# A change to a kernel

A Trainium2 kernel in Tile. Each change is traced through the code before it is run; then its result is given, and at the end why.

## The inputs

From the reference program:

~~~python
D_MODEL = 1024
BATCH = 1
SEQ = 256
DEPTH = 1
CONV_DIM = 512
CONV_WIDTH = 3
NSA_HEADS = 8
NSA_KV_GROUPS = 2
NSA_HPG = NSA_HEADS // NSA_KV_GROUPS
NSA_HEAD_DIM = 64
NSA_DIM = NSA_HEADS * NSA_HEAD_DIM
CMP_LEN = 32
CMP_STRIDE = 16
CMP_HIDDEN = 256
SLC_LEN = 64
SLC_TOPN = 8
SLC_FORCE_BONUS = 1e6
WINDOW = 512
NSA_QBLOCK = 64
GDN_HEADS = 4
GDN_HEAD_DIM = 128
GDN_DIM = GDN_HEADS * GDN_HEAD_DIM
GDN_CONV = 4
GDN_CHUNK = 64
N_BRANCH = 3
BRANCH_DIM = 512
IN_SPLITS = (3 * CONV_DIM, NSA_DIM, 6 * NSA_KV_GROUPS * NSA_HEAD_DIM, 3 * NSA_HEADS, 3 * GDN_DIM, GDN_DIM, GDN_HEADS, GDN_HEADS)
D_IN = 3 * CONV_DIM + NSA_DIM + 6 * NSA_KV_GROUPS * NSA_HEAD_DIM + 3 * NSA_HEADS + 4 * GDN_DIM + 2 * GDN_HEADS
MOE_GROUPS = 4
EXPERTS_PER_GROUP = 8
N_EXPERTS = MOE_GROUPS * EXPERTS_PER_GROUP
TOPK_IN_GROUP = 2
EXPERT_FF = 512
MOE_BLOCK = 256
RMS_EPS = 1e-6
NEG_INF = -1e30
DEPTH_2 = 4
N_MIXERS = 4
N_A = (DEPTH_2 + 3) // 4
N_B = (DEPTH_2 + 2) // 4
N_D = DEPTH_2 // 4
def setup_inputs(seed=0):
    out = dict(first_inputs(seed))
    for name, value in second_inputs(seed + 1).items():
        if name != "x":
            out[name + "_2"] = value
    return out
def setup_inputs(seed=0):
    import zlib
    import numpy as np
    out = dict(_drawn_inputs(seed))
    spreads = {}
    factors = {'nsa_qk_gain': 5.988,
     'cmp_pe': 8.0,
     'gdn_out_gain': 4.898,
     'b_gate': 8.0,
     'b_router_group': 5.395,
     'b_router_expert': 4.738,
     'ada_b_2': 5.105,
     'mlstm_norm_2': 8.0,
     'swa_sinks_2': 8.0,
     'hgrn_lower_bounds_2': 6.007,
     'hgrn_norm_2': 8.0,
     'diff_norm_2': 8.0}
    for name, (base, spread) in spreads.items():
        noise = np.random.default_rng([zlib.crc32(name.encode()), seed]).standard_normal(out[name].shape)
        drawn = base * np.exp(spread * noise) if base else spread * noise
        out[name] = __import__('jax').numpy.asarray(drawn.astype(out[name].dtype))
    for name, factor in factors.items():
        out[name] = (out[name] * factor).astype(out[name].dtype)
    return out
~~~

## The kernel

This version passes the check below. Parts that the changes do not touch are left out, as marked.

~~~python
import math
from contextlib import ExitStack
import numpy as np
import concourse.bass as bass
import concourse.tile as tile
from concourse import mybir
F32 = mybir.dt.float32
F32R = mybir.dt.float32r
BF16 = mybir.dt.bfloat16
I32 = mybir.dt.int32
AF = mybir.ActivationFunctionType
ALU = mybir.AluOpType
AX = mybir.AxisListType
PSUM = bass.MemoryType.PSUM
D = 1024
FFN = 2816
NFC = FFN // 256
# ... lines 18 to 35 left out
class Cols:
    def __init__(self):
        self.at, self.parts, self.n = {}, [], 0
    def add(self, name, a):
        self.at[name] = (self.n, a.shape[1])
# ... lines 41 to 110 left out
        same = (q // (2 * b)) == (f32 // (2 * b))
# ... lines 112 to 114 left out
        same = (p // (2 * b)) == (f // (2 * b))
# ... lines 116 to 141 left out
def pack(I):
    import ml_dtypes
    I = {k: np.asarray(v) for k, v in I.items()}
    A = {"x": I["x"].reshape(2, 128, D).transpose(1, 0, 2)}
# ... lines 146 to 150 left out
    at = {"cv": cv.at, "rv": rv.at, "cf": cf.at, "cb": cb.at, "cn": cn.at}
# ... lines 152 to 158 left out
    cols = [2840 + np.arange(1536),
# ... lines 160 to 178 left out
    A["cw2"] = np.concatenate([_kc(np.concatenate([w2[k], w2[k]], 1)).reshape(128, 256) for k in range(2)], 1)
    A["wr"] = _kc(np.concatenate([I["w_router_group"][0], I["w_router_expert"][0]], 1)).reshape(128, 288)
    eg, eu, ed = I["w_expert_gate"][0], I["w_expert_up"][0], I["w_expert_down"][0]
    n = 32
    gu = np.stack([eg, eu], 1).reshape(n, 2, 2, 4, 128, 512).transpose(0, 1, 2, 4, 3, 5).reshape(n, 4, 128, 2048)
    dn = ed.reshape(n, 2, 2, 128, D).transpose(0, 1, 3, 2, 4).reshape(n, 2, 128, 2048)
    A["we"] = np.concatenate([gu, dn], 1).reshape(16, 2, 6, 128, 2048).transpose(0, 2, 1, 3, 4).reshape(192, 128, 2048)
    ada = []
    for i in range(4):
        for s in range(2):
            ada.append(_blocks(I["ada_w_2"][i, s], 4, 512))
    A["ada"] = np.concatenate(ada, 0)
    ffn = []
    for i in range(4):
        wi, wo = I["ffn_w_in_2"][i], I["ffn_w_out_2"][i]
        g, u, d = _pieces(wi[:, :FFN], 256), _pieces(wi[:, FFN:], 256), _rows(wo, 2)
        ffn.append(np.stack([g, u, d], 1).reshape(-1, 128, 2048))
# ... lines 196 to 205 stand in the diff
    A["sw"] = _pieces(I["swa_w_in_2"][0][:, np.concatenate([sp, np.arange(1024, 1280)])], 256)
    A["swo"] = _rows(I["swa_w_out_2"][0][sp], 2)
    A["hw"] = _pieces(I["hgrn_w_in_2"][0], 256)
    A["hwo"] = _rows(I["hgrn_w_out_2"][0], 2)
    A["dw"] = _pieces(I["diff_w_in_2"][0], 256)
# ... lines 211 to 227 stand in the diff
            nc.sync.dma_start(out=self.x[:, 0], in_=A["x"][:, 0])
        self.const("cf", F32)
        if "x" in A:
            nc.sync.dma_start(out=self.x[:, 1], in_=A["x"][:, 1])
        self.const("cv", F32)
        self.ident = self.c("cf", "ident")
        self.ones = self.cst.tile([128, 128], F32, name="ones")
        nc.vector.memset(self.ones, 1.0)
        k = self.cst.tile([128, 8], F32, name="kc")
        self.K = {}
        for j, v in enumerate((-0.5, 1e-6, 4e-6, 512e-6, 0.5 * math.log(1.0 / 128))):
            nc.vector.memset(k[:, j:j + 1], v)
            self.K[v] = k[:, j:j + 1]
        self.flip = 0
    def late_consts(self):
        nc = self.nc
        n = self.A["rv"].shape[1]
        self.T["rv"] = self.cst.tile([128, n], F32, name="rv")
        nc.sync.dma_start(out=self.T["rv"], in_=self.A["rv"].to_broadcast([128, n]))
        self.const("cb", BF16)
        self.cond = self.cst.tile([128, 8, 32], F32, name="cond")
        nc.gpsimd.memset(self.cond, 0.0)
        cs = self.cst.tile([128, 8], F32, name="condt")
# ... lines 251 to 257 stand in the diff
        self.T[n] = t
    def pool(self, ctx, name, bufs, **kw):
        return ctx.enter_context(self.tc.tile_pool(name=name, bufs=bufs, reuse_waits="tile", **kw))
    def c(self, t, name):
        o, n = self.at[t][name]
        return self.T[t][:, o:o + n]
    def bank(self, tag="b"):
        return self.ps.tile([128, 512], F32, name="ps" + tag, tag=tag, bufs={"a": 2, "b": 3, "c": 3}[tag])
# ... lines 266 to 268 left out
    def copy(self, out, in_, scale=None):
        nc = self.nc
        self.flip ^= 1
        if self.flip:
            nc.scalar.activation(out, in_, AF.Copy, scale=1.0 if scale is None else scale)
        elif scale is None:
            nc.vector.tensor_copy(out, in_)
        else:
            nc.vector.tensor_scalar(out, in_, scale, None, op0=ALU.mult)
    def rpow(self, out, in_, scale, eps, n):
        nc = self.nc
# ... lines 280 to 285 stand in the diff
            t = self.next_slot()
        self.nc.sync.dma_start(out=t, in_=self.A[name][i])
        return t
    def next_slot(self):
        self.turn ^= 1
        return self.slot("raw" if self.turn or not self.both else "raw2")
    def slot(self, tag):
        return self.ring.tile([128, 2048], F32, name=tag, tag=tag, bufs=4)
    def split_into(self, raw, hi, lo):
# ... lines 295 to 302 stand in the diff
            lo = self.wsp.tile([128, 1024], F32R, name="wlo", tag="wlo")
            self.split_into(raw[:, p * 1024:(p + 1) * 1024], hi, lo)
            w.append((hi, lo))
        return w
    @staticmethod
    def kview(w, k, n, a=0, b=None):
        per = 1024 // n
        o = (k % per) * n
        return [t[:, o + a:o + (n if b is None else b)] for t in w[k // per]]
    def mm3(self, out, l, r, start, stop):
        mm = self.nc.tensor.matmul
        mm(out, l[0], r[0], start=start, stop=False)
        mm(out, l[0], r[1], start=False, stop=False)
        mm(out, l[1], r[0], start=False, stop=stop)
    def sl(self, p, *ix):
        return tuple(t[ix] for t in p)
    def gemm_s(self, w, h):
        ps = self.bank()
        for m in range(2):
            for k in range(8):
                self.mm3(ps[:, m * 256:(m + 1) * 256], self.kview(w, k, 256, m * 128, (m + 1) * 128),
                         [t[:, k, :] for t in h], k == 0, k == 7)
        return ps.rearrange("p (m n) -> p m n", m=2)
    def gemm_m(self, w, h):
        ps = self.bank()
        for i in range(2):
            for k in range(8):
# ... lines 330 to 339 stand in the diff
        loops = [(k, i, f) for k in range(2) for i in range(2) for f in range(2)]
        if last:
            loops.sort(key=lambda a: a[1:])
        for k, i, f in loops:
            self.mm3(acc[i][f], [t[:, i * 128:(i + 1) * 128] for t in ch[k]],
                     self.kview(w, k, D, f * 512, (f + 1) * 512), first and k == 0, last and k == 1)
# ... lines 346 to 349 left out
    def put_halves(self, hl, f, gp=False):
        self.nc.scalar.activation(hl[0], f, AF.Copy)
        (self.nc.gpsimd if gp else self.nc.vector).tensor_tensor(hl[1], f, hl[0].bitcast(F32), ALU.subtract)
    def cols(self, t, z, a, c, hl, tags, keep=None):
        nc = self.nc
        banks = [self.bank(g).rearrange("p (k n) -> p k n", k=4) for g in tags]
        r = slice(t * 128, t * 128 + 128)
        for k in range(8):
            nc.tensor.transpose(banks[k // 4][:, k % 4], z[:, k * 128:(k + 1) * 128], self.ident)
        for q in range(2):
            ks = slice(4 * q, 4 * q + 4)
            f = keep[:, ks, r] if keep is not None else self.small.tile([128, 4, 128], F32, name="hf", tag="hf")
            for k in range(4):
                ps, ak = banks[q][:, k], a[:, 4 * q + k:4 * q + k + 1]
                ck = None if c is None else c[:, 4 * q + k:4 * q + k + 1]
                if k % 2 and c is None:
                    nc.scalar.activation(f[:, k], ps, AF.Copy, scale=ak)
                elif k % 2:
                    nc.scalar.activation(f[:, k], ps, AF.Identity, scale=ak, bias=ck)
                elif c is None:
                    nc.vector.tensor_scalar(f[:, k], ps, ak, None, op0=ALU.mult)
# ... lines 371 to 378 stand in the diff
    def rms_cols(self, x, z, scr, a, hl, tags, keep=None):
        nc = self.nc
        ss = self.small.tile([128, 2], F32, name="ss")
        rs = self.small.tile([128, 2], F32, name="rs")
        for i in range(2):
            s, r = ss[:, i:i + 1], rs[:, i:i + 1]
            nc.scalar.activation(scr, x[:, i], AF.Square, accum_out=s)
            self.rpow(r, s, 1.0 / D, 1e-6, 1)
            nc.vector.tensor_scalar(z[:, i], x[:, i], r, None, op0=ALU.mult)
            self.cols(i, z[:, i], a, None, hl, tags[i], keep)
    def small_proj(self, P, w, n, h, **kw):
        nc = self.nc
        ps = self.bank("c")[:n, :256]
# ... lines 392 to 397 left out
        for i in range(2):
            nc.tensor.transpose(pt[:, i], u[:, i * 128:(i + 1) * 128], self.ident[:n, :n])
        return pt
    def transposed(self, pairs):
        for out, in_ in pairs:
            self.nc.tensor.transpose(out, in_, self.ident)
    def mixer1(self):
        nc, A, c = self.nc, self.A, self.c
# ... lines 406 to 423 stand in the diff
                wk = lambda k: wc[:, k * 12 + ch:k * 12 + ch + 1]
                u, y, th = ps[:, m], P.tile([128, 256], F32, name="cy", tag="w1k", bufs=4), P.tile([128, 256], F32, name="cth", tag="w1k", bufs=4)
                nc.scalar.activation(y, u, AF.Copy, scale=wk(3))
                for s in (1, 2, 3):
                    nc.vector.scalar_tensor_tensor(y[:, s:], u[:, :256 - s], wk(3 - s), y[:, s:], op0=ALU.mult, op1=ALU.add)
                last = nc.scalar.activation(th, y, AF.Tanh, scale=0.5)
# ... lines 430 to 433 left out
        self.put_halves(swh, sw)
        ps = self.small_proj(P, swh, 32, h, tag="w1k", bufs=4)
# ... lines 436 to 442 left out
        rb = lambda n, k: c("rv", n).unsqueeze(1).to_broadcast([128, 2, k])
# ... lines 444 to 455 left out
        ps = self.gemm_s(self.weights("w1", 8), h)
        self.head_norm64(P, ps, kT, [c("cv", "qk_gain")[:, j:j + 1] for j in (2, 3)])
        vr = P.tile([128, 2, 256], F32, name="vr")
        ps = self.gemm_m(self.weights("w1", 9), h)
        self.copy(vr, ps)
        B = []
        for kvi in range(2):
            ps = self.gemm_s(self.weights("w1", 10 + kvi), h)
            Bt = P.tile([128, 16, 2, 16], F32, name=f"cB{kvi}", tag="p4", bufs=2)
# ... lines 465 to 533 left out
        acc = self.out_proj("wout", 0, 4, lambda k: [t[:, k] for t in mh])
        for i in range(2):
            for f in range(2):
                sl = slice(f * 512, (f + 1) * 512)
# ... lines 538 to 542 left out
        nc.scalar.activation(out, out, AF.Exp, scale=-1.0)
# ... lines 544 to 559 left out
    def rsqrt_cols(self, out, ps, scale, eps, after=None):
        nc = self.nc
        with self.tc.issue_after(self.ln_table(after).ins) if after is not None else ExitStack():
            nc.scalar.activation(out, ps, AF.Ln, scale=scale, bias=self.K[eps])
        nc.scalar.activation(out, out, AF.Exp, scale=-0.5)
    def head_norm64(self, P, ps, out, gain):
        nc = self.nc
        sq = P.tile([128, 2, 256], F32, name="hsq", tag="w2p", bufs=2)
# ... lines 568 to 570 left out
        rs = P.tile([128, 2, 256], F32, name="hrs", tag="w2p", bufs=2)
# ... lines 572 to 574 left out
    def compress(self, P, P2, B):
# ... lines 576 to 601 left out
        ps = self.bank("c")[:, :32]
# ... lines 603 to 606 left out
        sq = P.tile([128, 32], F32, name="ksq", tag="w1k", bufs=4)
        nc.vector.tensor_tensor(sq, kr, kr, ALU.mult)
        ps = self.bank("c")[:, :32]
        nc.tensor.matmul(ps, self.ones, sq, start=True, stop=True)
# ... lines 611 to 618 left out
        ps = self.bank("c")[:, :128]
# ... lines 620 to 627 left out
    def delta_rule(self, P, P2, G, beta, g, last):
# ... lines 629 to 634 left out
        for j in range(4):
            sq = P.tile([128, 512], F32, name="hsq", tag="w2g", bufs=2)
# ... lines 637 to 640 left out
            rs = P.tile([128, 512], F32, name="hrs", tag="w2g", bufs=2)
# ... lines 642 to 645 left out
        ps = self.bank("a")[:, :8]
# ... lines 647 to 663 left out
        nc.scalar.activation(E, E, AF.Exp, scale=-1.0)
# ... lines 665 to 667 left out
        be = P.tile([128, 4], F32, name="be")
# ... lines 669 to 673 left out
        at = big[2]
# ... lines 675 to 678 left out
        for i in range(2):
            sl = slice(i * 128, (i + 1) * 128)
# ... lines 681 to 694 left out
        for i in range(2):
            sl = slice(i * 128, (i + 1) * 128)
# ... lines 697 to 704 left out
        ps = self.bank("a").rearrange("p (h n) -> p h n", h=4)
# ... lines 706 to 709 left out
        ps = self.bank("a").rearrange("p (h n) -> p h n", h=4)
# ... lines 711 to 714 left out
        ps = self.bank("a").rearrange("p (h n) -> p h n", h=4)
# ... lines 716 to 719 left out
        ps = self.bank("a").rearrange("p (h n) -> p h n", h=4)
# ... lines 721 to 723 left out
        ps = self.bank("a").rearrange("p (h n) -> p h n", h=4)
# ... lines 725 to 739 left out
    def delta_out(self, P, o, h):
        nc, c = self.nc, self.c
        for j in range(2):
            pz = self.gemm_s(self.weights("w1", 12 + j), h)
            oj = o[:, 2 * j:2 * j + 2]
            sq = P.tile([128, 2, 256], F32, name="hsq", tag="w2g", bufs=2)
# ... lines 746 to 748 left out
            rs = P.tile([128, 2, 256], F32, name="hrs", tag="w2g", bufs=2)
# ... lines 750 to 768 left out
        mm = nc.tensor.matmul
# ... lines 770 to 813 left out
    def nsa(self, P, P2, qT, kT, vr, kc, vblk, ng):
        nc, c = self.nc, self.c
        y = qT
        mm = nc.tensor.matmul
        for i in range(2):
# ... lines 819 to 844 left out
            for br in range(2):
                for gi in range(2):
# ... lines 847 to 860 left out
                    for hh in range(4):
                        nc.scalar.activation(p4[:, hh, :nk * 128], p4[:, hh, :nk * 128], AF.Exp, bias=mx[:, hh:hh + 1],
                                             scale=2.0 ** -(4 * gi + hh + 1), accum_out=sm[:, hh:hh + 1])
# ... lines 864 to 878 left out
    def route(self, P, h, wr):
# ... lines 880 to 888 left out
        ps = self.bank()[:, :72].rearrange("p (i n) -> p i n", i=2)
        for i in range(2):
            nc.tensor.matmul(ps[:, i], lt[:, i * 128:(i + 1) * 128], c("cf", "eye64")[:, :36], start=True, stop=True)
        T = lambda name, *s: P.tile([128, *s], F32, name=name)
        V = nc.vector
        bc = lambda a, *s: a.to_broadcast([128, *s])
        bre = bc(c("rv", "b_re").unsqueeze(1), 2, 32)
        lg, le = T("lg", 2, 4), T("le", 2, 32)
# ... lines 897 to 943 left out
        gate, asg = T("gate", 2, 32), T("asg", 2, 32)
# ... lines 945 to 951 left out
        mm = nc.tensor.matmul
        ps = self.bank()[:, :96].rearrange("p (i n) -> p i n", i=3)
# ... lines 954 to 969 left out
        return rank, gate, ni
    def experts(self, P2, hrow, rank, gate):
        nc, c = self.nc, self.c
        mm = nc.tensor.matmul
# ... lines 974 to 980 stand in the diff
                for e in range(2):
# ... lines 982 to 984 left out
                    nc.vector.tensor_scalar(pg[:, i, s], io, r, gate[:, i, 2 * q + e:2 * q + e + 1], op0=ALU.is_equal, op1=ALU.mult)
# ... lines 986 to 988 left out
            nc.scalar.activation(ct, ps, AF.Copy)
# ... lines 990 to 1014 left out
            yd = P2.tile([128, D], F32, name="yd")
            py = [self.bank(), self.bank()]
            for d in range(2):
                for k in range(2):
                    for f in range(2):
                        for e in range(2):
                            w = W[8 + 2 * d + e].rearrange("p (k n) -> p k n", n=D)
# ... lines 1022 to 1025 left out
            for i in range(2):
                for f in range(2):
                    mm(acc[i][f], ct[:, i * 128:(i + 1) * 128], yd[:, f * 512:(f + 1) * 512], start=q == 0, stop=q == 15)
        for i in range(2):
            for f in range(2):
                sl = self.x[:, i, f * 512:(f + 1) * 512]
                nc.vector.tensor_tensor(sl, acc[i][f], sl, ALU.add)
# ... lines 1033 to 1039 stand in the diff
        nc.gpsimd.dma_start(out=wr.rearrange("p k n -> p (k n)"), in_=A["wr"])
        gn = P.tile([128, D], F32, name="gn")
        nc.gpsimd.dma_start(out=gn, in_=A["rb"][24:25].to_broadcast([128, D]))
        h = self.act.tile([128, 2, D], F32, name="hrow", tag="xl")
        hT = self.act.tile([128, 8, 256], F32, name="hT", tag="xh")
        self.rms_cols(self.x, h, P2.tile([128, D], F32, name="sqs", tag="yd"), c("cv", "norm_ffn"), None, ("cc", "bb"), hT)
        for i in range(2):
            nc.gpsimd.tensor_tensor(h[:, i], h[:, i], gn, ALU.mult)
        rank, gate, ni = self.route(P, hT, wr)
# ... lines 1049 to 1078 stand in the diff
            for k in range(4):
                mm(pc[:, k:k + 1], t[:, k * 128:(k + 1) * 128], self.ones[:, 0:1], start=True, stop=True)
            o = sc[:, 4 * n:4 * n + 4]
            nc.vector.scalar_tensor_tensor(o, pc, 0.0 if n < 2 else 1.0, c("cv", f"adab{i}{s}")[:, 4 * n:4 * n + 4],
                                           op0=ALU.add, op1=ALU.add)
        def row():
            g = self.ada[i, s][2][:, (n - 4) * 512:(n - 3) * 512]
            pb = self.bank(tag)
            mm(pb, self.ones, t, start=True, stop=True)
            nc.vector.scalar_tensor_tensor(g, pb, 1.0, g, op0=ALU.add, op1=ALU.add)
        return columns if n < 4 else row
    def modulation(self, i, s, lo=0, hi=6, tag="b", second=False):
        late = None
        for n in range(lo, hi):
            f = self.mod_slice(i, s, n, tag, second)
            if late is not None:
                late()
            late = f
        late()
    def norm_add(self, i, s, acc, nxt, tags=("bb", "bc")):
# ... lines 1099 to 1130 stand in the diff
                late = nl
                if t == 0:
                    a1, sh = self.ada[nxt][:2]
                    ac = P.tile([128, 2, 8], F32, name="lnac")
                    nc.vector.tensor_tensor(ac[:, 0], g, a1, ALU.mult)
# ... lines 1136 to 1145 stand in the diff
                    e = nc.gpsimd if nxt is not None or t == 0 else nc.vector
                    e.tensor_tensor(self.x[:, t, sl], r[:, t, sl], lg[:, sl], ALU.mult)
                    e.tensor_tensor(self.x[:, t, sl], self.x[:, t, sl], lb[:, sl], ALU.add)
                    if nxt is not None:
                        nc.scalar.activation(self.x[:, t, sl], self.x[:, t, sl], AF.Copy, scale=ALPHA)
                    elif "out" in A:
                        nc.sync.dma_start(out=A["out"][:, t, sl], in_=self.x[:, t, sl])
        ctx.close()
        return h
    def first_input(self):
        a1, sh = self.ada[0, 0][:2]
# ... lines 1157 to 1160 left out
    def alpha(self):
        for t in range(2):
            self.nc.scalar.activation(self.x[:, t], self.x[:, t], AF.Copy, scale=ALPHA)
    def ffn(self, i, h):
        nc = self.nc
        acc = self.accs()
        pend = None
        with ExitStack() as ctx:
            P = self.pool(ctx, "ffn", 3)
# ... lines 1170 to 1176 stand in the diff
                    a = P.tile([128, 2, 256], F32, name="fa")
                    nc.scalar.activation(a, pg, AF.Silu)
                    pu = self.gemm_s(self.weights("ffn", b + 1), h)
                    if late is not None:
                        late()
                    nc.vector.tensor_tensor(a, pu, a, ALU.mult)
                    fh = [P.tile([128, 2, 256], F32R, name="fah"), P.tile([128, 2, 256], F32R, name="fal")]
# ... lines 1184 to 1194 stand in the diff
            h = self.norm_add(i, 0, acc, (i, 1), ("cc", "bb"))
            acc = self.ffn(i, h)
            h = self.norm_add(i, 1, acc, (i + 1, 0) if i < 3 else None)
    def mlstm(self, h):
        nc, tc, c = self.nc, self.tc, self.c
        mm = nc.tensor.matmul
# ... lines 1201 to 1212 stand in the diff
        nf = P.tile([128, 2, 4], F32, name="nf")
        nc.vector.tensor_scalar(nf, gt[:, :, 4:8], -1.0, None, op0=ALU.mult)
# ... lines 1215 to 1226 left out
        for i in range(2):
            nc.tensor.transpose(pI[:, i * 128:(i + 1) * 128], gt[:, i, 0:4], self.ident)
        Bt = P.tile([4, 256], F32, name="Bt")
        nc.vector.tensor_copy(Bt, pB)
        a = P.tile([4, 256], F32, name="at")
        nc.vector.tensor_tensor(a, pI, Bt, ALU.subtract)
        M = P.tile([4, 256], F32, name="M0", tag="Mt", bufs=2)
        nc.vector.tensor_scalar(M, a, 0.0, None, op0=ALU.max)
        s = 1
        while s < 256:
            M2 = P.tile([4, 256], F32, name="M1", tag="Mt", bufs=2)
            nc.vector.tensor_copy(M2[:, :s], M[:, :s])
            nc.vector.tensor_tensor(M2[:, s:], M[:, s:], M[:, :256 - s], ALU.max)
            M, s = M2, 2 * s
        nc.vector.tensor_tensor(Bt, Bt, M, ALU.add)
        pa = self.bank("a")[:, :8].rearrange("p (i n) -> p i n", i=2)
        for i in range(2):
            nc.tensor.transpose(pa[:, i], a[:, i * 128:(i + 1) * 128], self.ident[:4, :4])
# ... lines 1245 to 1247 left out
        Mb = P.tile([128, 4, 256], F32, name="Mb")
# ... lines 1249 to 1259 stand in the diff
            self.copy(qk[:, 2 * j:2 * j + 2], self.gemm_s(self.weights("mw", j), h))
# ... lines 1261 to 1263 left out
        le = c("cb", "le").unsqueeze(1).to_broadcast([128, 2, 128])
        def project(hh):
            v = P.tile([128, 2, 256], F32, name="mv", bufs=2)
            self.copy(v, self.gemm_m(self.weights("mw", 4 + hh), h))
            ps = self.gemm_s(self.weights("mw", 8 + hh), h)
            o2 = P.tile([128, 2, 256], F32, name="mo", bufs=2)
            nc.scalar.activation(o2, ps, AF.Tanh, scale=0.5)
# ... lines 1271 to 1274 left out
        def head(hh, v, o2):
            q, k = qk[:, hh], qk[:, 4 + hh]
            W = P2.tile([128, 384], F32, name="W")
            nc.vector.tensor_scalar(W[:, :256], Mb[:, hh], ar[:, 0, hh:hh + 1], 0.0, op0=ALU.subtract, op1=ALU.max)
            nc.vector.tensor_scalar(W[:, 256:], Mb[:, hh, 128:], ar[:, 1, hh:hh + 1], 0.0, op0=ALU.subtract, op1=ALU.max)
# ... lines 1280 to 1288 left out
            for out, l in ((pd, None), (pn[:, 0], 0), (pn[:, 1], 1)):
                lv = lambda i: self.ones if l is None else v[:, i, l * 128:(l + 1) * 128]
                mm(out, lv(0), W[:, :256], start=True, stop=False)
                mm(out[:, 128:], lv(1), W[:, 256:], start=False, stop=True)
# ... lines 1293 to 1297 left out
            nc.vector.tensor_tensor(hv, pn, d.unsqueeze(1).to_broadcast([128, 2, 256]), ALU.mult)
            sq = P2.tile([128, 2, 256], F32, name="msq")
            nc.scalar.activation(sq, hv, AF.Square)
            ps = self.bank("c")[:, :256]
            for m in range(2):
                mm(ps, self.ones, sq[:, m], start=m == 0, stop=m == 1)
            self.rsqrt_cols(d, ps, 1.0 / 256, 1e-6)
            nc.vector.tensor_tensor(hv, hv, d.unsqueeze(1).to_broadcast([128, 2, 256]), ALU.mult)
            nc.vector.tensor_tensor(hv, hv, o2, ALU.mult)
            self.put_halves([t[:, 2 * hh:2 * hh + 2] for t in y], hv)
        vo = project(0)
        for hh in range(4):
            head(hh, *vo)
# ... lines 1311 to 1317 stand in the diff
        nc, c = self.nc, self.c
        V = nc.vector
        P = self.cst
# ... lines 1321 to 1325 left out
        V.tensor_tensor(an, pf.unsqueeze(2).to_broadcast([128, 2, 8]), c("cf", "inv").unsqueeze(1).to_broadcast([128, 2, 8]), ALU.mult)
        k = P.tile([128, 2, 8], F32, name="rk_")
        MAGIC = 1.5 * 2.0 ** 23
        V.tensor_scalar(k, an, float(np.float32(1.0 / (2 * math.pi))), MAGIC, op0=ALU.mult, op1=ALU.add)
        V.tensor_scalar(k, k, MAGIC, None, op0=ALU.subtract)
# ... lines 1331 to 1347 left out
        V = self.nc.vector
# ... lines 1349 to 1360 left out
    def swa(self, h):
        nc, c = self.nc, self.c
        mm = nc.tensor.matmul
        V = nc.vector
        ctx = ExitStack()
        P = self.pool(ctx, "sw", 1)
        P2 = self.pool(ctx, "swb", 2)
# ... lines 1368 to 1385 left out
        def softmax(j, i, qT):
            W = (i + 1) * 128
# ... lines 1388 to 1418 left out
        def finish(j, yps):
            t = P2.tile([128, 2, 256], F32, name="yt")
            V.tensor_copy(t.rearrange("p a (i n) -> p a i n", i=2), yps.rearrange("p i a n -> p a i n"))
            self.put_halves([u[:, 2 * j:2 * j + 2] for u in y], t, gp=True)
# ... lines 1423 to 1428 left out
        late, nq = None, prepare(0)
        for j in range(4):
# ... lines 1431 to 1434 left out
            if late is not None:
                attend(j - 1, late)
            ps.append(softmax(j, 1, qT))
# ... lines 1438 to 1444 stand in the diff
        nc, c = self.nc, self.c
        mm = nc.tensor.matmul
        V = nc.vector
        ctx = ExitStack()
        P = self.pool(ctx, "df", 1)
        P2 = self.pool(ctx, "dfb", 2)
# ... lines 1451 to 1461 left out
        gn = P.tile([128, 1], F32, name="dgn")
        V.tensor_scalar(gn, c("cv", "dnorm"), 1.0 - LAM_INIT, None, op0=ALU.mult)
# ... lines 1464 to 1478 left out
        def softmax(i, qT, kT):
            W = (i + 1) * 128
# ... lines 1481 to 1483 left out
            for g in range(2):
# ... lines 1485 to 1488 left out
                for a in range(2):
                    k = 2 * a + g
                    V.tensor_tensor_reduce(p4[:, k, :W], ps[:, a, :W], mask, 1.0, 2 * NEG, ALU.add, ALU.max, mx[:, k:k + 1])
            V.tensor_scalar(mx, mx, -1.0, None, op0=ALU.mult)
            for k in range(4):
                nc.scalar.activation(p4[:, k, :W], p4[:, k, :W], AF.Exp, bias=mx[:, k:k + 1], accum_out=sm[:, k:k + 1])
            V.reciprocal(sm, sm)
            V.tensor_tensor(sm[:, 1::2], sm[:, 1::2], nl.to_broadcast([128, 2]), ALU.mult)
            for a in range(2):
                p0, p1 = p4[:, 2 * a, :W], p4[:, 2 * a + 1, :W]
# ... lines 1499 to 1501 left out
        def attend(j, ps, v):
            yps = self.bank("a").rearrange("p (a n) -> p a n", a=2)
            for i in range(2):
# ... lines 1505 to 1507 left out
                self.copy(pts[:, :, :i + 1], pt[:, :, :i + 1])
# ... lines 1509 to 1522 stand in the diff
            qT, kT, v = nx
# ... lines 1524 to 1526 left out
            if late is not None:
                attend(j - 1, *late)
            ps.append(softmax(1, qT, kT))
# ... lines 1530 to 1536 stand in the diff
        nc, tc, c = self.nc, self.tc, self.c
        mm = nc.tensor.matmul
        V = nc.vector
        ctx = ExitStack()
        P = self.pool(ctx, "hg", 1)
        P2 = self.pool(ctx, "hgb", 2)
        lb4 = P.tile([128, 4, 8], F32, name="lb4")
        hl = c("cv", "hlb").rearrange("p (j n) -> p j n", j=4)
        m = P.tile([128, 8], F32, name="lbm")
        V.tensor_tensor(m, hl[:, 0], hl[:, 1], ALU.max)
        for j in (2, 3):
            V.tensor_tensor(m, m, hl[:, j], ALU.max)
        V.tensor_tensor(lb4, hl, m.unsqueeze(1).to_broadcast([128, 4, 8]), ALU.subtract)
        nc.scalar.activation(lb4, lb4, AF.Exp)
        lb = P.tile([128, 8], F32, name="lb")
        V.tensor_tensor(lb, lb4[:, 1], lb4[:, 2], ALU.add)
        V.tensor_tensor(m, lb4[:, 0], lb4[:, 3], ALU.add)
        V.tensor_tensor(m, m, lb, ALU.add)
        V.reciprocal(m, m)
        V.tensor_tensor(lb, lb, m, ALU.mult)
        c1, nc1, c0 = (P.tile([128, 8], F32, name=n) for n in ("lc1", "lnc1", "lc0"))
# ... lines 1558 to 1564 stand in the diff
            for j in (2 * k, 2 * k + 1):
                ps = self.gemm_s(self.weights("hw", 4 + j), h)
                for m in range(2):
                    hh = 2 * j + m
                    th = P2.tile([128, 256], F32, name="hth")
                    nc.scalar.activation(th, ps[:, m], AF.Tanh, scale=0.5)
                    V.tensor_scalar(Fl[k][:, hh % 4], th, c1[:, hh:hh + 1], c0[:, hh:hh + 1], op0=ALU.mult, op1=ALU.add)
                    V.tensor_scalar(Kx[k][:, hh % 4], th, nc1[:, hh:hh + 1], c1[:, hh:hh + 1], op0=ALU.mult, op1=ALU.add)
            for j in (2 * k, 2 * k + 1):
                self.copy(Q[k][:, 2 * (j % 2):2 * (j % 2) + 2], self.gemm_s(self.weights("hw", j), h))
        def scores(k):
            q, kk, f = Q[k], Kx[k], Fl[k]
# ... lines 1577 to 1636 left out
        ins = []
# ... lines 1638 to 1648 left out
        for j in range(4):
            v, sg = ins[j]
# ... lines 1651 to 1659 left out
            nc.scalar.activation(o, ps, AF.Copy)
            sq = P2.tile([128, 2, 256], F32, name="hsq")
            nc.scalar.activation(sq, ps, AF.Square)
            ps = self.bank("c").rearrange("p (h n) -> p h n", h=2)
            mm(ps, self.ones, sq, start=True, stop=True)
            self.rsqrt_cols(sq, ps, 1.0 / 128, 1e-6)
            V.tensor_tensor(o, o, sq, ALU.mult)
            for m in range(2):
                hh = 2 * j + m
# ... lines 1669 to 1675 stand in the diff
    import concourse.bacc as bacc
    from concourse.bass_utils import run_bass_kernel_spmd
    arrays, at = pack(inputs)
    arrays = {f"in_{k}": v for k, v in arrays.items()}
    nc = bacc.Bacc("TRN2", target_bir_lowering=False, num_devices=1)
    A = {}
    for k, a in arrays.items():
        A[k[3:]] = nc.dram_tensor(k, a.shape, mybir.dt.from_np(a.dtype), kind="ExternalInput").ap()
    out = nc.dram_tensor("out_0", (128, 2, D), F32, kind="ExternalOutput").ap()
    with tile.TileContext(nc) as tc, ExitStack() as ctx:
        k = Kernel(ctx, tc, A, at)
# ... lines 1687 to 1689 left out
        k.second()
    r = run_bass_kernel_spmd(nc, [arrays], core_ids=[0])
    y = np.asarray(r.results[0]["out_0"])
    return np.ascontiguousarray(y.transpose(1, 0, 2)).reshape(1, 256, D)
~~~

## The check

Each version is built for the chip and then run in the instruction-level simulator with its race detector on. The run must end, and the outputs must be finite and agree with the reference within bounds. A version can fail by a data race, a semaphore race, a deadlock, NaN or inf, wrong values, a read of memory that it has not written, or a refusal by the build. The simulator fills memory that was never written with NaN and refuses most reads of bytes that still belong to an earlier tile. Tile gives a tile its slot at its first write; tiles of one tag take their slots in the order in which the code first writes them, while other ready work may be reordered; a deadlock over slots is found when the kernel is built.

## Change 1, to the kernel above

~~~diff
--- before.py
+++ after.py
@@ -196,10 +196,6 @@
     A["ffn"] = np.concatenate(ffn, 0)
     m = I["mlstm_w_in_2"][0]
     A["mw"] = _pieces(m[:, :3072], 256)
-    sel = np.zeros((4, 4, 128), np.float32)
-    for h in range(4):
-        sel[h, h] = 1
-    A["sel"] = sel.reshape(4, 512)
     A["mws"] = _kc(m[:, 3072:]).reshape(128, 64)
     A["mwo"] = _rows(I["mlstm_w_out_2"][0], 2)
     sp = np.concatenate([h * 64 + np.arange(64) for c in range(8) for h in (c, 8 + c)])
@@ -211,17 +207,16 @@
     A["dwo"] = _rows(I["diff_w_out_2"][0], 2)
     return {k: np.ascontiguousarray(v) for k, v in A.items()}, at
 class Kernel:
-    def __init__(self, ctx, tc, A, at, ring=8):
-        self.tc, self.nc, self.A, self.at, self.ring_n = tc, tc.nc, A, at, ring
+    def __init__(self, ctx, tc, A, at):
+        self.tc, self.nc, self.A, self.at, self.ctx = tc, tc.nc, A, at, ctx
         nc = self.nc
         self.cst = self.pool(ctx, "cst", 1)
-        self.wsp = self.pool(ctx, "wsp", 3)
         self.act = self.pool(ctx, "act", 1)
         self.small = self.pool(ctx, "small", 2)
         self.ps = self.pool(ctx, "ps", 4, space=PSUM)
         self.ring = self.pool(ctx, "ring", 4)
-        self.mod = self.pool(ctx, "mod", 2)
         self.both, self.turn = True, 0
+        self.ada, self.early = {}, {}
         self.x = self.cst.tile([128, 2, D], F32, name="xrow")
         self.T = {}
         if "x" in A:
@@ -251,7 +246,9 @@
         nc.scalar.activation(cs, self.c("cv", "c"), AF.Tanh, scale=0.5)
         nc.vector.tensor_scalar(cs, cs, 0.5, 0.5, op0=ALU.mult, op1=ALU.add)
         nc.vector.tensor_tensor(self.cond[:, :, 0], cs, self.c("cv", "c"), ALU.mult)
-        self.ada = {}
+        self.mws = self.cst.tile([128, 64], F32, name="mws")
+        if "mws" in self.A:
+            nc.sync.dma_start(out=self.mws, in_=self.A["mws"])
     def const(self, n, dt, pool=None):
         t = (pool or self.cst).tile([128, self.A[n].shape[1]], dt, name=n)
         self.nc.sync.dma_start(out=t, in_=self.A[n])
@@ -280,6 +277,8 @@
         nc.vector.tensor_scalar(out, in_, scale, eps, op0=ALU.mult, op1=ALU.add)
         return nc.gpsimd.tensor_tensor(out, out, self.K[-0.5].to_broadcast([128, n]), ALU.pow)
     def load(self, name, i, second=False):
+        if (name, i) in self.early:
+            return self.early.pop((name, i))
         if second:
             t = self.ring2.tile([128, 2048], F32, name="raw", tag="raw")
         else:
@@ -295,8 +294,11 @@
         nc = self.nc
         nc.scalar.activation(hi, raw, AF.Copy)
         nc.vector.tensor_tensor(lo, raw, hi.bitcast(F32), ALU.subtract)
-    def weights(self, name, i, raw=None):
-        raw = raw or self.load(name, i)
+    def weights(self, name, i, gate=None):
+        raw = self.load(name, i)
+        if gate is not None:
+            r = raw.rearrange("p (k n) -> p k n", k=2)
+            self.nc.gpsimd.tensor_tensor(r, r, gate.unsqueeze(1).to_broadcast([128, 2, D]), ALU.mult)
         w = []
         for p in range(2):
             hi = self.wsp.tile([128, 1024], F32R, name="whi", tag="whi")
@@ -330,10 +332,10 @@
                 self.mm3(ps[:, i * 256:(i + 1) * 256], [t[:, k, i * 128:(i + 1) * 128] for t in h],
                          self.kview(w, k, 256), k == 0, k == 7)
         return ps.rearrange("p (m n) -> p m n", m=2)
-    def out_proj(self, name, i0, n, chunks):
+    def out_proj(self, name, i0, n, chunks, gate=None):
         acc = self.accs("bbba")
         for j in range(n):
-            w = self.weights(name, i0 + j)
+            w = self.weights(name, i0 + j, gate)
             self.down(acc, w, [chunks(2 * j), chunks(2 * j + 1)], j == 0, j == n - 1)
         return acc
     def down(self, acc, w, ch, first, last):
@@ -371,8 +373,9 @@
                 else:
                     nc.vector.tensor_scalar(f[:, k], ps, ak, ck, op0=ALU.mult, op1=ALU.add)
             if hl is not None:
-                nc.scalar.activation(hl[0][:, ks, r], f, AF.Copy)
+                last = nc.scalar.activation(hl[0][:, ks, r], f, AF.Copy)
                 nc.vector.tensor_tensor(hl[1][:, ks, r], f, hl[0][:, ks, r].bitcast(F32), ALU.subtract)
+        return last if hl is not None else None
     def to_cols(self, z, a, c, hl, tags=("bb", "bc"), keep=None):
         for t in range(2):
             self.cols(t, z[:, t], a, c, hl, tags[t], keep)
@@ -406,18 +409,20 @@
         x = self.x
         ctx = ExitStack()
         P = self.pool(ctx, "p1", 1)
+        self.wsp = self.pool(ctx, "p1w", 4)
         PL = self.pool(ctx, "p1l", 1)
         P2 = self.pool(ctx, "p1b", 2)
         self.both = False
         h = self.halves([128, 8, 256], "x")
         self.rms_cols(x, x, P.tile([128, D], F32, name="scr", tag="p4", bufs=2), c("cv", "norm_mix"), h, ("bb", "bc"))
-        raw = [self.load("w1", j) for j in range(3)]
+        for j in range(3):
+            self.early["w1", j] = self.load("w1", j)
         sw = P.tile([128, 256], F32, name="w1s", tag="i1", bufs=5)
         nc.sync.dma_start(out=sw, in_=A["w1s"])
         self.late_consts()
         G = PL.tile([128, 12, 256], F32, name="G", tag="G")
         for j in range(6):
-            ps = self.gemm_s(self.weights("w1", j, raw[j] if j < 3 else None), h)
+            ps = self.gemm_s(self.weights("w1", j), h)
             for m in range(2):
                 ch = 2 * j + m
                 wc = c("cv", "gconv")
@@ -974,7 +979,7 @@
         io = c("cf", "iota64")
         acc = self.accs()
         for q in range(16):
-            W = [self.load("we", 12 * q + k, k % 4 == 3) for k in range(12)]
+            W = [self.load("we", 12 * q + k, k % 7 in (2, 4, 6)) for k in range(12)]
             pm = P2.tile([128, 2, 128], F32, name="pm")
             pg = P2.tile([128, 2, 128], F32, name="pgm")
             for i in range(2):
@@ -1033,7 +1038,8 @@
     def moe(self):
         nc, tc, A, c = self.nc, self.tc, self.A, self.c
         ctx = ExitStack()
-        self.ring2 = self.pool(ctx, "ring2", 3)
+        self.mod = self.pool(self.ctx, "mod", 2)
+        self.ring2 = self.pool(ctx, "ring2", 6)
         P = self.pool(ctx, "moe", 1)
         P2 = self.pool(ctx, "moeb", 2)
         wr = P.tile([128, 8, 36], F32, name="wr")
@@ -1049,30 +1055,37 @@
         self.modulation(0, 0, second=True)
         self.rope_tables()
         self.experts(P2, h, rank, gate)
+        for j in range(4):
+            self.early["mw", j] = self.load("mw", j)
         rv = nc.values_load(ni[0:1, 0:1], min_val=0, max_val=3)
         with tc.If(rv > 0):
             with tc.For_i(0, rv, 1):
                 nc.vector.tensor_scalar(rank, rank, -64.0, None, op0=ALU.add)
                 self.experts(P2, h, rank, gate)
         ctx.close()
-    def mod_slice(self, i, s, n, tag="b", second=False):
+    def mod_slice(self, i, s, n, tag="b", second=False, pe=True):
         nc, c, A = self.nc, self.c, self.A
         mm = nc.tensor.matmul
         if (i, s) not in self.ada:
             sc = self.mod.tile([128, 16], F32, name="adac", bufs=3)
             self.ada[i, s] = [sc[:, 8:16], sc[:, 0:8], None, sc]
         sc = self.ada[i, s][3]
-        W = [self.load("ada", (2 * i + s) * 12 + 2 * n + d, second and (2 * n + d) % 4 == 3).rearrange("p (k n) -> p k n", n=512)
+        W = [self.load("ada", (2 * i + s) * 12 + 2 * n + d, second and (2 * n + d) % 7 in (2, 4, 6)).rearrange("p (k n) -> p k n", n=512)
              for d in range(2)]
-        ps = self.bank(tag)
-        for d in range(2):
-            for k in range(4):
-                mm(ps[32 * k:32 * k + 32], self.cond[:, 4 * d + k], W[d][:, k], start=d == 0, stop=d == 1)
         t = self.mod.tile([128, 512], F32, name="adap")
-        nc.scalar.activation(t, ps, AF.Copy)
+        if pe:
+            ps = self.bank(tag)
+            for d in range(2):
+                for k in range(4):
+                    mm(ps[32 * k:32 * k + 32], self.cond[:, 4 * d + k], W[d][:, k], start=d == 0, stop=d == 1)
+            nc.scalar.activation(t, ps, AF.Copy)
+        else:
+            nc.vector.tensor_scalar(t, W[0][:, 0], self.cond[:, 0, 0:1], None, op0=ALU.mult)
+            for k in range(1, 8):
+                nc.vector.scalar_tensor_tensor(t, W[k // 4][:, k % 4], self.cond[:, k, 0:1], t, op0=ALU.mult, op1=ALU.add)
         if n == 4:
             gb = self.mod.tile([128, D], F32, name="adag")
-            nc.gpsimd.dma_start(out=gb, in_=A["rb"][16 + 2 * i + s:17 + 2 * i + s].to_broadcast([128, D]))
+            nc.sync.dma_start(out=gb, in_=A["rb"][16 + 2 * i + s:17 + 2 * i + s].to_broadcast([128, D]))
             self.ada[i, s][2] = gb
         def columns():
             pc = self.bank(tag)[:, :4]
@@ -1099,32 +1112,29 @@
         nc, c, A = self.nc, self.c, self.A
         ctx = ExitStack()
         P = self.pool(ctx, "ln", 1)
-        gate = self.ada[i, s][2]
         st = P.tile([128, 2, 2, 6], F32, name="lnst")
         mv = P.tile([128, 2, 2], F32, name="lnmv")
         rs = P.tile([128, 2], F32, name="lnrs")
         nm = P.tile([128, 2], F32, name="lnnm")
         r, lgb = (self.next_slot().rearrange("p (t n) -> p t n", t=2) for _ in range(2))
         lg, lb = lgb[:, 0], lgb[:, 1]
-        nc.gpsimd.dma_start(out=lg, in_=A["rb"][2 * i + s:2 * i + s + 1].to_broadcast([128, D]))
-        nc.gpsimd.dma_start(out=lb, in_=A["rb"][8 + 2 * i + s:9 + 2 * i + s].to_broadcast([128, D]))
+        nc.sync.dma_start(out=lg, in_=A["rb"][2 * i + s:2 * i + s + 1].to_broadcast([128, D]))
+        nc.sync.dma_start(out=lb, in_=A["rb"][8 + 2 * i + s:9 + 2 * i + s].to_broadcast([128, D]))
         g, b = c("cv", f"lng{i}{s}"), c("cv", f"lnb{i}{s}")
         h, late = None, None
         if nxt is not None:
             late = self.mod_slice(*nxt, 3, "a")
         for t in range(2):
-            eng = nc.gpsimd if t == 0 else nc.vector
             for f in range(2):
                 sl = slice(f * 512, (f + 1) * 512)
-                nc.vector.tensor_tensor(r[:, t, sl], acc[t][f], gate[:, sl], ALU.mult)
-                eng.tensor_tensor(r[:, t, sl], self.x[:, t, sl], r[:, t, sl], ALU.add)
+                nc.vector.tensor_tensor(r[:, t, sl], acc[t][f], self.x[:, t, sl], ALU.add)
                 nc.vector.bn_stats(st[:, t, f], r[:, t, sl])
             nc.vector.bn_aggr(mv[:, t], st[:, t])
             last = self.rpow(rs[:, t:t + 1], mv[:, t, 1:2], 1.0, 1e-5, 1)
             nc.vector.scalar_tensor_tensor(nm[:, t:t + 1], mv[:, t, 0:1], -1.0, rs[:, t:t + 1], op0=ALU.mult, op1=ALU.mult)
             for f in range(2):
                 z = r[:, t, f * 512:(f + 1) * 512]
-                nc.scalar.activation(z, z, AF.Identity, scale=rs[:, t:t + 1], bias=nm[:, t:t + 1])
+                la = nc.scalar.activation(z, z, AF.Identity, scale=rs[:, t:t + 1], bias=nm[:, t:t + 1])
             if nxt is not None:
                 nl = self.mod_slice(*nxt, 4 + t, "a")
                 late()
@@ -1136,10 +1146,10 @@
                     nc.vector.tensor_tensor(ac[:, 1], b, a1, ALU.mult)
                     nc.vector.tensor_tensor(ac[:, 1], ac[:, 1], sh, ALU.add)
                     h = self.halves([128, 8, 256], "x")
-                self.cols(t, r[:, t], ac[:, 0], ac[:, 1], h, tags[t])
+                la = self.cols(t, r[:, t], ac[:, 0], ac[:, 1], h, tags[t])
         if late is not None:
             late()
-        with self.tc.issue_after(last.ins):
+        with self.tc.issue_after(last.ins), self.tc.issue_after(la.ins):
             for t in range(2):
                 for f in range(2):
                     sl = slice(f * 512, (f + 1) * 512)
@@ -1170,7 +1180,7 @@
             for j in range(NFC + 1):
                 late = None
                 if NFC - 3 <= j < NFC and i < 3:
-                    late = self.mod_slice(i + 1, 0, j - NFC + 3)
+                    late = self.mod_slice(i + 1, 0, j - NFC + 3, pe=False)
                 if j < NFC:
                     b = (i * NFC + j) * 3
                     pg = self.gemm_s(self.weights("ffn", b), h)
@@ -1184,11 +1194,12 @@
                     self.put_halves(fh, a)
                 if pend is not None:
                     jj, p = pend
-                    w = self.weights("ffn", (i * NFC + jj) * 3 + 2)
+                    w = self.weights("ffn", (i * NFC + jj) * 3 + 2, self.ada[i, 1][2])
                     self.down(acc, w, [[t[:, k] for t in p] for k in range(2)], jj == 0, jj == NFC - 1)
                 pend = (j, fh)
         return acc
     def second(self):
+        self.wsp = self.pool(self.ctx, "wsp", 4)
         h = self.first_input()
         for i in range(4):
             acc = (self.mlstm, self.swa, self.hgrn2, self.diff)[i](h)
@@ -1201,12 +1212,9 @@
         ctx = ExitStack()
         P = self.pool(ctx, "ml", 1)
         P2 = self.pool(ctx, "mlb", 2)
-        sel = P.tile([4, 4, 128], F32, name="sel")
-        nc.gpsimd.dma_start(out=sel.rearrange("p h n -> p (h n)"), in_=self.A["sel"])
-        w = P.tile([128, 64], F32, name="spw")
-        nc.gpsimd.dma_start(out=w, in_=self.A["mws"])
+        sel = lambda k: self.ident[:4, k:k + 1].to_broadcast([4, 128])
         wh = [P.tile([128, 64], F32R, name="spwh"), P.tile([128, 64], F32R, name="spwl")]
-        self.put_halves(wh, w)
+        self.put_halves(wh, self.mws)
         ps = self.small_proj(P, wh, 8, h)
         gt = P.tile([128, 2, 8], F32, name="gt")
         nc.vector.tensor_tensor(gt, ps, c("rv", "m_bg").unsqueeze(1).to_broadcast([128, 2, 8]), ALU.add)
@@ -1249,11 +1257,11 @@
         for q in range(2):
             ps = self.bank("a").rearrange("p (h n) -> p h n", h=2)
             for k in range(2):
-                mm(ps[:, k], sel[:, 2 * q + k], Bt, start=True, stop=True)
+                mm(ps[:, k], sel(2 * q + k), Bt, start=True, stop=True)
             nc.scalar.activation(em[:, 2 * q:2 * q + 2], ps, AF.Exp, scale=-1.0)
             ps = self.bank("a").rearrange("p (h n) -> p h n", h=2)
             for k in range(2):
-                mm(ps[:, k], sel[:, 2 * q + k], M, start=True, stop=True)
+                mm(ps[:, k], sel(2 * q + k), M, start=True, stop=True)
             nc.vector.tensor_copy(Mb[:, 2 * q:2 * q + 2], ps)
         qk = P.tile([128, 8, 256], F32, name="qk")
         for j in range(4):
@@ -1311,7 +1319,7 @@
             if hh < 3:
                 vo = project(hh + 1)
         self.modulation(0, 1, 0, 3)
-        acc = self.out_proj("mwo", 0, 4, lambda k: [t[:, k] for t in y])
+        acc = self.out_proj("mwo", 0, 4, lambda k: [t[:, k] for t in y], self.ada[0, 0][2])
         ctx.close()
         return acc
     def rope_tables(self):
@@ -1438,7 +1446,7 @@
             late = ps
         self.modulation(1, 1, 0, 3)
         attend(3, late)
-        acc = self.out_proj("swo", 0, 4, lambda k: [t[:, k] for t in y])
+        acc = self.out_proj("swo", 0, 4, lambda k: [t[:, k] for t in y], self.ada[1, 0][2])
         ctx.close()
         return acc
     def diff(self, h):
@@ -1509,14 +1517,14 @@
                 for a in range(2):
                     for t in range(i + 1):
                         mm(yps[:, a, i * 128:(i + 1) * 128], v[:, t, a * 128:(a + 1) * 128], pts[:, a, t], start=t == 0, stop=t == i)
-            t, sq, rs = (P2.tile([128, 512], F32, name=n) for n in ("yt", "ysq", "yrs"))
+            t, sq = (P2.tile([128, 512], F32, name=n) for n in ("yt", "ysq"))
             yf = yps.rearrange("p a n -> p (a n)")
             V.tensor_copy(t, yf)
             nc.scalar.activation(sq, yf, AF.Square)
             ps = self.bank("a")
             mm(ps, self.ones, sq, start=True, stop=True)
-            self.rsqrt_cols(rs, ps, 1.0 / 128, 1e-6)
-            V.scalar_tensor_tensor(t, t, gn, rs, op0=ALU.mult, op1=ALU.mult)
+            self.rsqrt_cols(sq, ps, 1.0 / 128, 1e-6)
+            V.scalar_tensor_tensor(t, t, gn, sq, op0=ALU.mult, op1=ALU.mult)
             self.put_halves([u[:, 2 * j:2 * j + 2] for u in y], t.rearrange("p (a n) -> p a n", a=2))
         late, nx = None, prepare(0)
         for j in range(4):
@@ -1530,7 +1538,7 @@
             late = (ps, v)
         self.modulation(3, 1, 0, 3)
         attend(3, *late)
-        acc = self.out_proj("dwo", 0, 4, lambda k: [t[:, k] for t in y])
+        acc = self.out_proj("dwo", 0, 4, lambda k: [t[:, k] for t in y], self.ada[3, 0][2])
         ctx.close()
         return acc
     def hgrn2(self, h):
@@ -1558,7 +1566,8 @@
         V.tensor_scalar(c1, lb, -0.5, 0.5, op0=ALU.mult, op1=ALU.add)
         V.tensor_scalar(nc1, c1, -1.0, None, op0=ALU.mult)
         V.tensor_tensor(c0, lb, c1, ALU.add)
-        Q = [P.tile([128, 4, 256], F32, name=f"hq{k}") for k in range(2)]
+        Q = self.next_slot().rearrange("p (k h n) -> p k h n", k=2, h=4)
+        Q = [Q[:, k] for k in range(2)]
         Kx = [P.tile([128, 4, 256], F32, name=f"hk{k}") for k in range(2)]
         Fl = [P.tile([128, 4, 256], F32, name=f"hf{k}") for k in range(2)]
         def project(k):
@@ -1669,7 +1678,7 @@
                 V.scalar_tensor_tensor(o[:, m], o[:, m], c("cv", "hnorm")[:, hh:hh + 1], sg[:, m], op0=ALU.mult, op1=ALU.mult)
             self.put_halves([t[:, 2 * j:2 * j + 2] for t in y], o)
         self.modulation(2, 1, 0, 3)
-        acc = self.out_proj("hwo", 0, 4, lambda k: [t[:, k] for t in y])
+        acc = self.out_proj("hwo", 0, 4, lambda k: [t[:, k] for t in y], self.ada[2, 0][2])
         ctx.close()
         return acc
 def kernel(**inputs):
~~~

### Trace

1. Hunks in order.
- `pack`: the `sel` input goes.
- `__init__`: `wsp` and `mod` leave it; `self.ctx`, `ada`, `early` are added.
- `late_consts`: `mws` [128,64] in `cst`, loaded on sync.
- `load`: returns and pops `early` entries.
- `weights`: optional `gate`, a GpSimd in-place multiply on the ring tile.
- `out_proj`: passes `gate` on.
- `cols`: returns the last ScalarE copy.
- `mixer1`: pool `p1w` (4 bufs) as `wsp`; three `w1` pieces go through `early`.
- `experts`: ring2 pattern `k % 7 in (2, 4, 6)`.
- `moe`: `mod` opened on `self.ctx`; ring2 3→6; four `mw` pieces loaded into ring slots before `tc.If`.
- `mod_slice`: same pattern; `pe=False` path on VectorE; `adag` load on sync.
- `norm_add`: gate multiply removed, sync loads, second `issue_after`.
- `ffn`: `pe=False`; gate on the down weights.
- `second`: new `wsp` (4).
- `mlstm`: `sel` as a broadcast of `ident`; `self.mws`.
- Four mixers pass `ada[i, 0][2]`; `diff` reuses `sq` for `rs`; `hgrn2` puts `Q` in a ring slot.

2. Is the gate algebra kept? Before: r = x + gate·acc with gate along the D output columns. `down` reads `kview(w, k, D, ...)`, per = 1, so half p is k-chunk p with D columns. The view `"p (k n) -> p k n", k=2` times `gate` broadcast over k scales output column n by gate[n] on every row. `gb` is the same on all partitions (broadcast load plus a `ones` matmul). The product is equal, and hi/lo splitting follows the multiply. All three operands are SBUF fp32, legal for GpSimd.

3. Is the gate complete before its earlier read? For `nxt`, `norm_add` makes slices 4 and 5 and closes with `if late is not None: late()`, so both `row()` updates are traced before `ffn` or the next mixer. For (0,0), `self.modulation(0, 0, second=True)` covers n = 0..5. Tag `adag` has 2 slots: (i,1) is first written in `norm_add(i,0)`, when (i,0) has had its last read in `out_proj`, which is earlier than before.

4. `pe=False`: t[p, c] = Σk cond[p,k,0]·W[k//4][p,k%4,c]. The PE path leaves partial sums on partitions 0, 32, 64, 96 and zeros elsewhere. `columns()` contracts t with `self.ones[:, 0:1]` over all partitions, so both total Σp Σk. `tensor_scalar` writes all of t first. `self.cond[:, k, 0:1]` is a [128,1] fp32 scalar, and all inputs start at partition 0. Only n = 0,1,2 use this path.

5. `sel(k)`: `ident[:4, k:k+1]` broadcast to [4,128] gives lhsT[p, m] = 1 when p = k, the old `sel[h, h] = 1`. It is a step-0 fp32 stationary operand starting at partition 0. The Trainium skill does not say whether a zero column step is accepted; this is an open build risk.

6. Slot counts in `experts`. Ring2 takes k = 2, 4, 6, 9, 11, five of six slots. The ring takes k = 0,1,3,5,7,8,10, seven tiles. The passing pattern put nine in the ring and three in ring2. With `self.both` true the ring has raw and raw2, 8 slots; nine tiles against 8 means W[k] were already released within a trip. The line that resets `both` is left out. `self.slot("raw2")` is what the 8 + 3 layout implies, and `norm_add` holds two slots plus loads.

7. Do the four early `mw` tiles starve the conditional `experts`? They alternate tags: two raw, two raw2, held until `mlstm`. Inside the loop body each tag has two free slots, four in all, for seven ring tiles per q.
- k = 0,1,3,5 fill the four. k = 7, 8 and 10 need releases.
- Layout: index 12q + 2·piece + e, pieces gate-half0, gate-half1, up-half0, up-half1, down0, down1.
- The down loop reads W[8..11]: ring 8 and 10, ring2 9 and 11. W8 and W10 come three and... in ring order positions 5 and 6, opposite tags, and need only positions 1–4 released, which happens once gate/up finish.
- Gate/up use ring tiles 0,1,3,5,7. W7 (position 4) shares a tag with W0 and W3 and needs W0 released. If the matmuls go by piece, W0 is finished before W7 is read and no cycle forms. If one PE group needed all of W0..7 interleaved, it would deadlock. Those lines (990–1014) are left out.
- Evidence from the passing code: W8 loads there needed no more than one release, which says nothing on the order among 0..7. The printed down loop runs `d`, `k`, `f`, `e`, piece outermost, finishing both experts' piece d before d+1.
- Seven ring tiles per q flip the tag parity each trip; the count per tag alternates 4/3 and the argument holds for either parity.
The DMAs sit on one sync queue, those of one tag in trace order; for its slot, load k waits on readers of earlier loads of its tag.

8. Do the early tiles survive the loop? They are written before `tc.If`, are not touched in it, and are popped by `weights("mw", j)` for j = 0..3 in `mlstm`. Between, `first_input` and the `mlstm` head show no ring loads. `project` loads `mw` 4.. fresh. No entry is popped twice, since the loop body only asks for `we`.

9. Pool lifetimes. `mod` is opened on the outer stack before `ring2`, and `ctx.close()` pops ring2, moe, moeb above it: properly nested. `p1w` closes with `mixer1`; `moe` calls no `weights` in the printed lines; `second` opens `wsp` after `moe`. `mixer1` uses no `mod_slice` in print.

10. Space. `wsp` is 2 tags × 4 KiB × bufs: 24→32 KiB. In `mixer1`: +8 KiB, minus `mod` (adap 4, adag 8, about 12 KiB). In `moe`: −24 KiB `wsp`, +24 KiB ring2, level. In `second`: +8 KiB, offset by `Q` (8 KiB, hgrn2), `yrs` (4 KiB, diff), `sel` (about 2 KiB, mlstm). Totals cannot be formed.

11. `Q` holds one ring slot, 2·4·256 = 2048 floats, exact. Its tag keeps three slots, and `weights` frees each raw after the split. `project(k)` writes both head pairs of Q[k] before `scores(k)`.

12. `issue_after(la.ins)`: `la` is the ScalarE copy of `cols(1)`, or the last Identity when `nxt` is None. The only ScalarE work in the block, the ALPHA scale, feeds nothing that `la` needs. `self.x` is read at the add before being rewritten, ordered by Tile. `rms_cols` with `hl=None` returns None without touching `last`.

13. `diff`: the matmul reads `sq`, then `rsqrt_cols` overwrites it from `ps`, which depends on that matmul. `mws` is loaded in `late_consts`, long before `mlstm`.

14. No printed line yields a certain fault. The riskiest change is the four ring slots held across the `If`/`For_i`, which leaves four slots for seven tiles; the move of W2, W4, W6 into the six-slot ring2 and the piece-outermost order of the down loop limit the need to W0's release before W7. A slot deadlock ranks first, space or the broadcast lhsT second. The forecast is a pass.

Verdict before the run: it passes the check (chance of passing: 62 in 100).

### Result

The version deadlocked.

~~~text
DeadlockException: Deadlock detected!
Tile adag_11736 (needed by I-11737, InstDMACopy from kernel.py::1088) is waiting for a slot of tag 'adag' (without tag= or offset=, a tile's tag is its name) of pool 'mod' (bufs=2); all of that tag's slots are held by adag_4217, adag_9753.
Tile raw2_6380 (needed by I-6362, BassTileConditionalBlock from kernel.py::1061) is waiting for a slot of tag 'raw2' (without tag= or offset=, a tile's tag is its name) of pool 'ring' (bufs=4); only 2 of that tag's slots are held (by raw2_6340, raw2_6344), but this control-flow block can't start until as many are free as its body uses.
If the tiles on a line above must be live at the same time, raise bufs= for their tag or give some of them another tag.
  line 1694, in kernel: with tile.TileContext(nc) as tc, ExitStack() as ctx:
~~~

## Trying a fix

The second line is the root: the block at line 1061, `with tc.If(rv > 0):`, cannot start while raw2_6340 and raw2_6344 are held. `moe` now loads four `mw` tiles before it, two per tag, and only `mlstm` reads them, after the block. The block's `experts` call makes 16 × 7 ring loads, likely 56 per tag, so it wants all four slots of raw2; two are free. Step 7 counted releases inside the body, but the slots must be free at its start. The adag line follows: adag_4217, slice (0,0), is last read in `mlstm`'s `out_proj`, behind the block; adag_9753 is (0,1), and adag_11736, (1,0), queues third. A repair must leave the ring empty at the block. Loading after it keeps the prefetch ahead of `mlstm` and costs no SBUF.

~~~diff
--- before.py
+++ after.py
@@ -1056,6 +1056,4 @@
         self.rope_tables()
         self.experts(P2, h, rank, gate)
-        for j in range(4):
-            self.early["mw", j] = self.load("mw", j)
         rv = nc.values_load(ni[0:1, 0:1], min_val=0, max_val=3)
         with tc.If(rv > 0):
@@ -1063,4 +1061,6 @@
                 nc.vector.tensor_scalar(rank, rank, -64.0, None, op0=ALU.add)
                 self.experts(P2, h, rank, gate)
+        for j in range(4):
+            self.early["mw", j] = self.load("mw", j)
         ctx.close()
     def mod_slice(self, i, s, n, tag="b", second=False, pe=True):
~~~

With the loads after the block, every earlier ring tile has its last reader before it, so raw and raw2 can both drain to four free slots. The four `mw` tiles then take two slots per tag and are popped first in `mlstm`, which releases adag (0,0) for (1,0). The move adds no bytes and no tag. What remains are faults the deadlock may have hidden: the broadcast `sel` operand and the ring slot held by `Q`. None shows a certain fault, so a pass is likely. Chance of passing: 85 in 100.

The patched version passed the check.

The run confirms that moving the four loads behind the block ends the deadlock and that the `adag` line needed no edit of its own; the patched version was not run on a chip. The patch cures the fault for the check. "A repair must leave the ring empty" rests on the likely need of all four slots: enough free slots suffice. It gives up any overlap of these loads with the conditional block. A separate tag with slots of its own could keep that, if the extra SBUF fits, which the printed lines do not settle.

## Why change 1 failed

The message gives the rule that decides the case: a control-flow block "can't start until as many are free as its body uses". Slots that come free inside the body do not help it to start. Before the change, no `mw` tile was loaded ahead of the `If`; `mlstm` loaded them itself, so no ring tile waited for a reader behind the block.

On a chip. The build stops while the instructions are being ordered, so no program exists and nothing reaches a chip.

The trace in hindsight. Step 7 reached the right lines and counted correctly: "each tag has two free slots, four in all, for seven ring tiles per q". It then assumed that slots inside the block are given and returned one by one, as in straight-line code: "If the matmuls go by piece, W0 is finished before W7 is read and no cycle forms." It never asked what the `If` needs at entry. A Tile `If` is scheduled as one unit, and the printed code shows tiles of `raw` and `raw2` written before it, read only after it, with the same tags used inside.

Step 14 therefore closed the risk wrongly with "limit the need to W0's release before W7"; the order of matmuls was not what decided the case. Step 8 checked only that the tiles survive. The other risks named, space and the broadcast `sel(k)`, stand in the patched version too, so they did not make this version fail; that settles nothing about the chip.

To carry over. When a tile, such as a prefetch, is written ahead of a `tc.If` or dynamic loop and read only after it, check whether its tag is also used in the body. Count the slots free at the block's entry against what the body uses, at most the tag's `bufs`; the turnover inside it does not help the block to start.
